# A change to a kernel

A Trainium2 kernel in Tile. Each change is traced through the code before it is run; then its result is given, and at the end why.

## The inputs

From the reference program:

~~~python
D_MODEL = 1024
BATCH = 1
SEQ = 512
DEPTH = 2
DEC_BATCH = 1
DEC_SEQ = 512
PAST_LEN = 128
N_MIXERS = 2
N_FGROUPS = 8
F_GROUP = D_MODEL // N_FGROUPS
HEAD_DIM = 128
N_HEADS = D_MODEL // HEAD_DIM
N_KV_HEADS = 2
KV_GROUP = N_HEADS // N_KV_HEADS
QKV_DIM = (N_HEADS + 2 * N_KV_HEADS) * HEAD_DIM
AXIS_DIM = HEAD_DIM // 2
ROPE_THETA = 10000.0
GRID_W = 64
Q_BLOCK = 128
D_FF = 4 * D_MODEL
EPS = 1e-6
kernel_name = "fourier_gqa_axial_hybrid_encoder"
_drawn_inputs = setup_inputs
def setup_inputs(seed: int = 0) -> dict:
    key = jax.random.key(seed)
    ks = jax.random.split(key, 16)
    n_a = (DEPTH + N_MIXERS - 1) // N_MIXERS
    n_b = DEPTH // N_MIXERS
    f32 = jnp.float32
    def w(k, shape, fan_in):
        return jax.random.normal(k, shape, f32) * (fan_in ** -0.5)
    def gain(k, shape):
        return 1.0 + 0.02 * jax.random.normal(k, shape, f32)
    return {
        "x_prompt": jax.random.normal(ks[0], (BATCH, SEQ, D_MODEL), f32),
        "x_sample": jax.random.normal(ks[1], (DEC_BATCH, DEC_SEQ, D_MODEL), f32),
        "fourier_norm": gain(ks[2], (n_a, D_MODEL)),
        "fourier_w_out": w(ks[3], (n_a, D_MODEL, D_MODEL), D_MODEL),
        "attn_norm": gain(ks[4], (n_b, D_MODEL)),
        "attn_w_qkv": w(ks[5], (n_b, D_MODEL, QKV_DIM), D_MODEL),
        "attn_q_norm": gain(ks[6], (n_b, HEAD_DIM)),
        "attn_k_norm": gain(ks[7], (n_b, HEAD_DIM)),
        "attn_w_o": w(ks[8], (n_b, N_HEADS * HEAD_DIM, D_MODEL), N_HEADS * HEAD_DIM),
        "mlp_norm": gain(ks[9], (DEPTH, D_MODEL)),
        "mlp_w_up": w(ks[10], (DEPTH, D_MODEL, D_FF), D_MODEL),
        "mlp_w_down": w(ks[11], (DEPTH, D_FF, D_MODEL), D_FF),
        "final_norm": gain(ks[12], (D_MODEL,)),
    }
def setup_inputs(seed=0):
    import zlib
    import numpy as np
    out = dict(_drawn_inputs(seed))
    spreads = {}
    factors = {'fourier_norm': 4.252,
     'attn_norm': 8.0,
     'attn_q_norm': 8.0,
     'attn_k_norm': 8.0,
     'final_norm': 2.895}
    for name, (base, spread) in spreads.items():
        noise = np.random.default_rng([zlib.crc32(name.encode()), seed]).standard_normal(out[name].shape)
        drawn = base * np.exp(spread * noise) if base else spread * noise
        out[name] = __import__('jax').numpy.asarray(drawn.astype(out[name].dtype))
    for name, factor in factors.items():
        out[name] = (out[name] * factor).astype(out[name].dtype)
    return out
~~~

## The kernel

This version passes the check below.

~~~python
import math
from contextlib import ExitStack
import numpy as np
import concourse.bass as bass
import concourse.tile as tile
from concourse import mybir
from concourse._compat import with_exitstack
from concourse.masks import make_identity
F32 = mybir.dt.float32
F32R = mybir.dt.float32r
BF16 = mybir.dt.bfloat16
AF = mybir.ActivationFunctionType
ALU = mybir.AluOpType
AX = mybir.AxisListType
P = 128
D = 1024
S = 512
NSEQ = 2
NT = S // P
KC = D // P
DFF = 4096
NF = DFF // P
NH = 8
NKV = 2
HD = 128
EPS = 1e-6
GRID_W = 64
ROPE_THETA = 10000.0
FG = 2
@with_exitstack
def trunk_kernel(ctx, tc, x_in, y_out, dcos, dsin, feat, rope, gfour, gcol, grow, gfin,
                 w_four, w_nyq, w_qkv, w_o, w_up, w_down):
    nc = tc.nc
    ctx.enter_context(nc.allow_low_precision(reason="operands split into float32r halves"))
    cons = ctx.enter_context(tc.tile_pool(name="cons", bufs=1))
    rawp = ctx.enter_context(tc.tile_pool(name="rawp", bufs=3))
    wp = ctx.enter_context(tc.tile_pool(name="wp", bufs=6))
    act = ctx.enter_context(tc.tile_pool(name="act", bufs=32))
    tmp = ctx.enter_context(tc.tile_pool(name="tmp", bufs=7))
    sm = ctx.enter_context(tc.tile_pool(name="sm", bufs=24))
    psp = ctx.enter_context(tc.tile_pool(name="psp", bufs=8, space=bass.MemoryType.PSUM))
    drm = ctx.enter_context(tc.tile_pool(name="drm", bufs=1, space=bass.MemoryType.DRAM))
    n_ = [0]
    def nm(s):
        n_[0] += 1
        return f"{s}_{n_[0]}"
    def slot(shape, dt):
        return act.tile(shape, dt, tag="u4", name=nm("u"))
    def tm(shape=(P, 512), dt=F32):
        return tmp.tile(list(shape), dt, tag="t2", name=nm("t"))
    def small(n=4):
        return sm.tile([P, n], F32, tag="s", name=nm("s"), padded_shape=[P, 8])
    def ps():
        return psp.tile([P, 512], F32, tag="ps", name=nm("ps"))
    def f32(ap):
        return ap.bitcast(F32)
    def mm3(out, lh, ll, rh, rl, first, last):
        nc.tensor.matmul(out, lh, rh, start=first, stop=False)
        nc.tensor.matmul(out, lh, rl, start=False, stop=False)
        nc.tensor.matmul(out, ll, rh, start=False, stop=last)
    def split(dst_hi, dst_lo, src):
        nc.scalar.copy(dst_hi, src)
        nc.vector.tensor_sub(dst_lo, src, f32(dst_hi))
    def split_scaled(dst_hi, dst_lo, src, scale):
        nc.scalar.activation(dst_hi, src, AF.Copy, scale=scale)
        nc.vector.scalar_tensor_tensor(dst_lo, src, scale, f32(dst_hi), ALU.mult, ALU.subtract)
    def load_w(src):
        raw = rawp.tile([P, 1024], F32, tag="raw", name=nm("raw"))
        nc.sync.dma_start(raw, src)
        w = wp.tile([P, 2, 1024], F32R, tag="w", name=nm("w"))
        split(w[:, 0], w[:, 1], raw)
        return w
    def sumsq(xt, out):
        junk = tm((P, 1024), BF16)
        nc.scalar.activation(junk, xt, AF.Square, accum_out=out)
    def rsqrt(out, ss, n, inv):
        v, s, t = small(n), small(n), small(n)
        nc.vector.tensor_scalar(v[:, :n], ss, inv, EPS, ALU.mult, ALU.add)
        nc.scalar.activation(s[:, :n], v[:, :n], AF.Sqrt)
        r = small(n)
        nc.vector.reciprocal(r[:, :n], s[:, :n])
        nc.vector.tensor_mul(t[:, :n], r[:, :n], r[:, :n])
        nc.vector.tensor_mul(t[:, :n], t[:, :n], v[:, :n])
        nc.vector.tensor_scalar(t[:, :n], t[:, :n], -0.5, 1.5, ALU.mult, ALU.add)
        nc.vector.tensor_mul(out, r[:, :n], t[:, :n])
    xa = {}
    def load_x(q, t):
        xa[q, t] = slot([P, D], F32)
        nc.sync.dma_start(xa[q, t], x_in[q][t * P : (t + 1) * P, :])
    def table(src, n):
        raw = rawp.tile([P, n], F32, tag="raw", name=nm("raw"))
        nc.sync.dma_start(raw, src)
        return raw
    gr = slot([P, D], F32)
    nc.sync.dma_start(gr, gfour.to_broadcast([P, D]))
    for t in range(2):
        load_x(0, t)
    raw = table(dcos, 3 * 258)
    tabs = [slot([P, D], F32R) for _ in range(2)]
    cosT = [t[:, :516].rearrange("p (a b) -> p a b", a=2) for t in tabs]
    for c in range(2):
        split(cosT[c][:, 0], cosT[c][:, 1], raw[:, c * 258 : (c + 1) * 258])
    altT = tabs[0][0:1, 516:774]
    nc.scalar.copy(altT, raw[0:1, 516:774])
    for t in range(2, NT):
        load_x(0, t)
    raw = table(dsin, 512)
    sinT = slot([P, 2, 512], F32R)
    split(sinT[:, 0], sinT[:, 1], raw)
    raw = table(feat, 846)
    fslot = slot([P, D], F32R)
    ft = fslot[:, :512].rearrange("p (a b) -> p a b", a=2)
    split(ft[:, 0], ft[:, 1], raw[:, :256])
    nyqT = fslot[0:8, 512:1024]
    nc.scalar.copy(nyqT, raw[0:8, 334:846])
    pickT = tabs[1][:, 516:594]
    nc.scalar.copy(pickT, raw[:, 256:334])
    gc = cons.tile([P, 3 * KC], F32, name="gc")
    nc.sync.dma_start(gc, gcol)
    for t in range(NT):
        load_x(1, t)
    ident = cons.tile([P, P], F32, name="ident")
    make_identity(nc, ident)
    mask = cons.tile([P, 1], F32, name="mask")
    nc.vector.memset(mask, 1.0)
    nc.vector.memset(mask[0:1, :], 0.0)
    ee, oo, ny = {}, {}, {}
    def front(q, c):
        ss, r = small(2), small(2)
        pm = []
        for i in range(2):
            xt = xa[q, 2 * c + i]
            sumsq(xt, ss[:, i : i + 1])
            xg = slot([P, D], F32)
            (nc.gpsimd if i else nc.vector).tensor_mul(xg, xt, gr)
            p, m = tm(), tm()
            nc.vector.tensor_add(p, xg[:, :512], xg[:, 512:])
            nc.vector.tensor_sub(m, xg[:, :512], xg[:, 512:])
            pm.append((p, m))
        rsqrt(r[:, :2], ss[:, :2], 2, 1.0 / D)
        (p1, m1), (p2, m2) = pm
        nc.scalar.activation(p1, p1, AF.Copy, scale=r[:, 0:1])
        nc.scalar.activation(m1, m1, AF.Copy, scale=r[:, 0:1])
        n32 = sm.tile([P, 16], F32, tag="n32", name=nm("n32"), bufs=2)
        n = sm.tile([P, 2, 16], F32R, tag="ny", name=nm("ny"), bufs=4)
        for k, op in ((0, ALU.add), (1, ALU.subtract)):
            nc.vector.scalar_tensor_tensor(n32[:, 8 * k : 8 * k + 8], m2[:, 0:512:64], r[:, 1:2],
                                           m1[:, 0:512:64], ALU.mult, op)
        split(n[:, 0], n[:, 1], n32)
        nc.vector.scalar_tensor_tensor(m2, m2, r[:, 1:2], m1, ALU.mult, ALU.subtract)
        if c == 0:
            nc.vector.scalar_tensor_tensor(m2[0:1, :], p2[0:1, :], r[0:1, 1:2], p1[0:1, :],
                                           ALU.mult, ALU.subtract)
        nc.vector.scalar_tensor_tensor(p2, p2, r[:, 1:2], p1, ALU.mult, ALU.add)
        e, o = slot([P, 2, 512], F32R), slot([P, 2, 512], F32R)
        split(e[:, 0], e[:, 1], p2)
        split(o[:, 0], o[:, 1], m2)
        ee[q, c], oo[q, c], ny[q, c] = e, o, n
    def seq_even(o, lh0, lh1, alt):
        for c in range(2):
            mm3(o, lh0[c], lh1[c], cosT[c][:, 0], cosT[c][:, 1], c == 0, False)
        nc.tensor.matmul(o, alt[0], altT, start=False, stop=False)
        nc.tensor.matmul(o, alt[1], altT, start=False, stop=True)
    def seq_nyq(q):
        o = ps()
        seq_even(o[0:8, :258], [ny[q, c][:, 0, 0:8] for c in range(2)],
                 [ny[q, c][:, 1, 0:8] for c in range(2)],
                 [ny[q, 0][0:1, i, 8:16] for i in range(2)])
        an = slot([P, 2, 258], F32R)
        split(an[0:8, 0], an[0:8, 1], o[0:8, :258])
        return an
    def seq_stage(q, j):
        js = slice(j * P, (j + 1) * P)
        o, v = ps(), ps()
        seq_even(o[:, :258], [ee[q, c][:, 0, js] for c in range(2)],
                 [ee[q, c][:, 1, js] for c in range(2)],
                 [oo[q, 0][0:1, i, js] for i in range(2)])
        for c in range(2):
            cs = slice(c * 256, (c + 1) * 256)
            mm3(v[:, :256], oo[q, c][:, 0, js], oo[q, c][:, 1, js],
                sinT[:, 0, cs], sinT[:, 1, cs], c == 0, c == 1)
        a, b = slot([P, 2, 258], F32R), tm((P, 2, 256), F32R)
        split(a[:, 0], a[:, 1], o[:, :258])
        split(b[:, 0], b[:, 1], v[:, :256])
        return a, b
    u256 = cons.tile([P, 4, 2, 34], F32R, name="u256")
    nc.gpsimd.memset(f32(u256), 0.0)
    n256 = cons.tile([72, 34], F32R, name="n256")
    nc.gpsimd.memset(f32(n256), 0.0)
    uv, un = {}, {}
    def feat_stage(q, j, a, b, an, en):
        u, v = ps(), ps()
        mm3(u[:, :258], ft[:, 0, 0:P], ft[:, 1, 0:P], a[:, 0], a[:, 1], True, False)
        nyt = nyqT[:, j * P : (j + 1) * P]
        nc.tensor.matmul(u[:, :258], nyt, an[0:8, 0], start=False, stop=False)
        nc.tensor.matmul(u[:, :258], nyt, an[0:8, 1], start=False, stop=True)
        mm3(v[:, :256], ft[:, 0, P:], ft[:, 1, P:], b[:, 0], b[:, 1], True, True)
        ent = pickT[:, 6 - 2 * j : 78 - 2 * j]
        nc.tensor.matmul(en[0:72, :258], ent, a[:, 0], start=j == 0, stop=False)
        nc.tensor.matmul(en[0:72, :258], ent, a[:, 1], start=False, stop=j == 3)
        t = slot([P, 2, 512], F32R)
        split(t[:, 0, 0:256], t[:, 1, 0:256], u[:, :256])
        split(u256[:, j, 0, 32 * q : 32 * q + 1], u256[:, j, 1, 32 * q : 32 * q + 1], u[:, 256:257])
        split(t[:, 0, 256:], t[:, 1, 256:], v[:, :256])
        uv[q, j] = t
    def nyq_out(q, en):
        t = slot([P, 256], F32R)
        for d, src in ((t[0:72], en[0:72, :256]), (n256[:, 32 * q : 32 * q + 1], en[0:72, 256:257])):
            nc.scalar.copy(d, src)
            nc.vector.tensor_sub(d[64:72], src[64:72], f32(d[64:72]))
        un[q] = t
    for q in range(NSEQ):
        for c in range(2):
            front(q, c)
    for q in range(NSEQ):
        an, en, prev = seq_nyq(q), ps(), None
        for j in range(4):
            ab = seq_stage(q, j)
            if prev is not None:
                feat_stage(q, j - 1, *prev, an, en)
            prev = ab
        feat_stage(q, 3, *prev, an, en)
        nyq_out(q, en)
    def load_fold(j, op):
        ra = rawp.tile([P, 1024], F32, tag="raw", name=nm("raw"))
        rb = rawp.tile([P, 1024], F32, tag="raw", name=nm("raw"))
        nc.sync.dma_start(ra, w_four[0, j])
        nc.sync.dma_start(rb, w_four[1, j])
        nc.gpsimd.tensor_tensor(ra, ra, rb, op)
        return ra
    def product(o, lhs, ws, extra=None):
        for k in range(4):
            (lh, ll), (wh, wl) = lhs[k], ws[k]
            a, b = k == 0, k == 3 and extra is None
            for l, w, first, last in ((lh, wh, a, False), (lh, wl, False, False), (ll, wh, False, b)):
                for i in range(2):
                    nc.tensor.matmul(o[i], l, w[:, i * 512 : (i + 1) * 512], start=first, stop=last)
        if extra is not None:
            for i in range(2):
                nc.tensor.matmul(o[i], extra[0], extra[1][:, i * 512 : (i + 1) * 512],
                                 start=False, stop=True)
    we, wo = [], []
    for j in range(4):
        ra = load_fold(j, ALU.add)
        w = wp.tile([P, 2, 1024], F32R, tag="w", name=nm("w"))
        split(w[:, 0], w[:, 1], ra)
        we.append((w[:, 0], w[:, 1]))
    ra = rawp.tile([P, 1024], F32, tag="raw", name=nm("raw"))
    rb = rawp.tile([P, 1024], F32, tag="raw", name=nm("raw"))
    nc.sync.dma_start(ra[0:72], w_nyq[0])
    nc.sync.dma_start(rb[0:72], w_nyq[1])
    nc.gpsimd.tensor_sub(ra[0:72], ra[0:72], rb[0:72])
    wn = wp.tile([P, 2, 1024], F32R, tag="w", name=nm("w"))[0:72, 0]
    nc.scalar.copy(wn, ra[0:72])
    nc.vector.tensor_sub(wn[32:64], ra[32:64], f32(wn[32:64]))
    for j in range(4):
        ra = load_fold(j, ALU.subtract)
        wh, wl = slot([P, 1024], F32R), slot([P, 1024], F32R)
        split(wh, wl, ra)
        wo.append((wh, wl))
    for q in range(NSEQ):
        for i in range(2):
            o = (ps(), ps())
            ns = slice(i * P, (i + 1) * P)
            product(o, [(uv[q, k][:, 0, ns], uv[q, k][:, 1, ns]) for k in range(4)], we,
                    (un[q][0:72, ns], wn))
            xe, xo = xa[q, 2 * i], xa[q, 2 * i + 1]
            for h in range(2):
                sl = slice(h * 512, (h + 1) * 512)
                nc.vector.tensor_add(xe[:, sl], o[h], xe[:, sl])
                if i == 0:
                    nc.vector.scalar_tensor_tensor(xo[:, sl], o[h], mask, xo[:, sl],
                                                   ALU.mult, ALU.add)
                else:
                    nc.vector.tensor_add(xo[:, sl], o[h], xo[:, sl])
    o = (ps(), ps())
    product((o[0][0:34], o[1][0:34]), [(u256[:, k, 0], u256[:, k, 1]) for k in range(4)], we, (n256, wn))
    for q in range(NSEQ):
        for h in range(2):
            sl = slice(h * 512, (h + 1) * 512)
            nc.vector.tensor_add(xa[q, 1][0:1, sl], o[h][32 * q : 32 * q + 1, :], xa[q, 1][0:1, sl])
    for q in range(NSEQ):
        for i in range(2):
            o = (ps(), ps())
            ns = slice(256 + i * P, 256 + (i + 1) * P)
            product(o, [(uv[q, k][:, 0, ns], uv[q, k][:, 1, ns]) for k in range(4)], wo)
            xe, xo = xa[q, 2 * i], xa[q, 2 * i + 1]
            for h in range(2):
                sl = slice(h * 512, (h + 1) * 512)
                nc.vector.tensor_add(xe[:, sl], o[h], xe[:, sl])
                nc.vector.tensor_sub(xo[:, sl], xo[:, sl], o[h])
    def proj_acc(parts, ws, cols):
        o = (ps(), ps())
        n = len(parts)
        for k in range(n):
            hi, lo = parts[k][:, 0, cols], parts[k][:, 1, cols]
            w = ws[k]
            a, b = k == 0, k == n - 1
            nc.tensor.matmul(o[0], hi, w[:, 0, 0:512], start=a, stop=False)
            nc.tensor.matmul(o[1], hi, w[:, 0, 512:1024], start=a, stop=False)
            nc.tensor.matmul(o[0], hi, w[:, 1, 0:512], start=False, stop=False)
            nc.tensor.matmul(o[1], hi, w[:, 1, 512:1024], start=False, stop=False)
            nc.tensor.matmul(o[0], lo, w[:, 0, 0:512], start=False, stop=b)
            nc.tensor.matmul(o[1], lo, w[:, 0, 512:1024], start=False, stop=b)
        return o
    def out_proj(src, w_ap, q, t, kh, ws):
        o = proj_acc([src[q, 4 * kh + k] for k in range(4)], ws, slice(t * P, (t + 1) * P))
        for i in range(2):
            sl = slice(i * 512, (i + 1) * 512)
            nc.vector.tensor_add(xa[q, t][:, sl], o[i], xa[q, t][:, sl])
    def make_hT(q, g0):
        tiles = []
        for k in range(KC):
            pt = ps()
            for t in range(NT):
                nc.tensor.transpose(pt[:, t * P : (t + 1) * P],
                                    xa[q, t][:, k * P : (k + 1) * P], ident)
            h = slot([P, 2, 512], F32R)
            split_scaled(h[:, 0], h[:, 1], pt, gc[:, g0 + k : g0 + k + 1])
            tiles.append(h)
        return tiles
    def stats(q):
        ss = small(NT)
        for t in range(NT):
            sumsq(xa[q, t], ss[:, t : t + 1])
        return ss
    def rms2(q):
        ss, v, r = stats(q), small(NT), sm.tile([P, NT], F32, tag="r2", name=nm("r2"), bufs=4)
        nc.vector.tensor_scalar(v[:, :NT], ss[:, :NT], 1.0 / D, EPS, ALU.mult, ALU.add)
        nc.vector.reciprocal(r, v[:, :NT])
        return r
    def mlp(l, hT, r2):
        def up(fc):
            w = load_w(w_up[l, fc])
            o = (ps(), ps())
            for k in range(KC):
                wh, wl = w[:, 0, k * P : (k + 1) * P], w[:, 1, k * P : (k + 1) * P]
                a, b = k == 0, k == KC - 1
                for q in range(NSEQ):
                    nc.tensor.matmul(o[q], wh, hT[q][k][:, 0], start=a, stop=False)
                    nc.tensor.matmul(o[q], wh, hT[q][k][:, 1], start=False, stop=False)
                for q in range(NSEQ):
                    nc.tensor.matmul(o[q], wl, hT[q][k][:, 0], start=False, stop=b)
            res = []
            for q in range(NSEQ):
                r, a = tm(), tm()
                nc.scalar.activation(r, o[q], AF.Relu)
                nc.vector.tensor_mul(a, r, r)
                t = slot([P, 2, 512], F32R)
                split(t[:, 0], t[:, 1], a)
                res.append(t)
            return res
        def down(g, ats, last):
            ws = [load_w(w_down[l, g * FG + i]) for i in range(FG)]
            for q in range(NSEQ):
                for t in range(NT):
                    o = proj_acc([ats[i][q] for i in range(FG)], ws, slice(t * P, (t + 1) * P))
                    for i in range(2):
                        sl = slice(i * 512, (i + 1) * 512)
                        nc.vector.scalar_tensor_tensor(
                            xa[q, t][:, sl], o[i], r2[q][:, t : t + 1], xa[q, t][:, sl],
                            ALU.mult, ALU.add)
                    if last is not None:
                        last(q, t)
        pend = None
        for g in range(NF // FG):
            ats = [up(g * FG + i) for i in range(FG)]
            if pend is not None:
                down(g - 1, pend, None)
            pend = ats
        return lambda last: down(NF // FG - 1, pend, last)
    hT = [make_hT(0, 0), make_hT(1, 0)]
    r2 = [rms2(0), rms2(1)]
    fin = mlp(0, hT, r2)
    park = drm.tile([NSEQ, NT, P, D], F32, name="park")
    def parked(q, t):
        nc.sync.dma_start(park[q, t], xa[q, t])
    fin(parked)
    hT = [make_hT(0, KC), make_hT(1, KC)]
    rs = []
    for q in range(NSEQ):
        ss = stats(q)
        r = sm.tile([P, NT], F32, tag="rs", name=nm("rs"), bufs=2)
        rsqrt(r, ss[:, :NT], NT, 1.0 / D)
        rs.append(r)
    gb = tm((P, 4, HD))
    nc.sync.dma_start(gb, grow.to_broadcast([P, 4, HD]) if hasattr(grow, "to_broadcast") else grow)
    rraw = rawp.tile([P, 2, NT, HD], F32, tag="raw", name=nm("raw"))
    nc.sync.dma_start(rraw, rope)
    rt = {}
    for which, sc in (("q", HD ** -0.5), ("k", 1.0)):
        r = slot([P, 2, NT, HD], F32)
        gi = 0 if which == "q" else 2
        for i in range(2):
            for t in range(NT):
                nc.vector.scalar_tensor_tensor(r[:, i, t], rraw[:, i, t], sc, gb[:, gi + i],
                                               ALU.mult, ALU.mult)
        rt[which] = r
    def qkv(cg, q, t, ws):
        o = ps()
        cols = slice(t * P, (t + 1) * P)
        for k in range(KC):
            w = ws[k // 2]
            c = (k % 2) * 512
            mm3(o, hT[q][k][:, 0, cols], hT[q][k][:, 1, cols],
                w[:, 0, c : c + 512], w[:, 1, c : c + 512], k == 0, k == KC - 1)
        return o
    def norm_rope(raw, nh, table, t, outs):
        ss, r = small(nh), small(nh)
        junk = tm((P, nh * HD), BF16)
        for h in range(nh):
            nc.scalar.activation(junk[:, h * HD : (h + 1) * HD], raw[:, h * HD : (h + 1) * HD],
                                 AF.Square, accum_out=ss[:, h : h + 1])
        rsqrt(r[:, :nh], ss[:, :nh], nh, 1.0 / HD)
        t1, t2 = tm((P, nh * HD)), tm((P, nh * HD))
        for h in range(nh):
            hsl = slice(h * HD, (h + 1) * HD)
            nc.vector.scalar_tensor_tensor(t1[:, hsl], raw[:, hsl], r[:, h : h + 1],
                                           table[:, 0, t], ALU.mult, ALU.mult)
            rv = raw[:, hsl].rearrange("p (a b c) -> p a b c", a=2, b=2)
            tv = t2[:, hsl].rearrange("p (a b c) -> p a b c", a=2, b=2)
            sv = table[:, 1, t].rearrange("p (a b c) -> p a b c", a=2, b=2)
            for b in range(2):
                nc.vector.scalar_tensor_tensor(tv[:, :, b], rv[:, :, 1 - b], r[:, h : h + 1],
                                               sv[:, :, b], ALU.mult, ALU.mult)
        for dst, h0, n in outs:
            sl = slice(h0 * HD, (h0 + n) * HD)
            nc.vector.tensor_add(dst, t1[:, sl], t2[:, sl])
    vt, kr, kT, qr = {}, {}, {}, {}
    for cg in (2, 0, 1):
        ws = [load_w(w_qkv[cg, u]) for u in range(4)]
        for q in range(NSEQ):
            if cg == 2:
                vt[q] = (slot([P, NT, 256], F32R), slot([P, NT, 256], F32R))
                kr[q] = slot([P, NT, 256], F32)
            else:
                for i in range(2):
                    qr[q, 2 * cg + i] = slot([P, NT, 256], F32)
            for t in range(NT):
                o = qkv(cg, q, t, ws)
                r = rs[q][:, t : t + 1]
                if cg == 2:
                    raw = tm((P, 256))
                    nc.scalar.activation(raw, o[:, :256], AF.Copy, scale=r)
                    split_scaled(vt[q][0][:, t], vt[q][1][:, t], o[:, 256:], r)
                    norm_rope(raw, NKV, rt["k"], t, [(kr[q][:, t], 0, 2)])
                else:
                    raw = tm()
                    nc.scalar.activation(raw, o, AF.Copy, scale=r)
                    norm_rope(raw, 4, rt["q"], t,
                              [(qr[q, 2 * cg + i][:, t], 2 * i, 2) for i in range(2)])
            if cg == 2:
                for h in range(NKV):
                    pt = ps()
                    for t in range(NT):
                        nc.tensor.transpose(pt[:, t * P : (t + 1) * P],
                                            kr[q][:, t, h * HD : (h + 1) * HD], ident)
                    kk = slot([P, 2, 512], F32R)
                    split(kk[:, 0], kk[:, 1], pt)
                    kT[q, h] = kk
    oT = {}
    def transpose_q(q, h):
        pt = ps()
        c = (h % 2) * HD
        for t in range(NT):
            nc.tensor.transpose(pt[:, t * P : (t + 1) * P], qr[q, h // 2][:, t, c : c + HD], ident)
        qT = slot([P, 2, 512], F32R)
        split(qT[:, 0], qT[:, 1], pt)
        return qT
    def scores(q, h, qT, t):
        kk = kT[q, h // 4]
        s = ps()
        cols = slice(t * P, (t + 1) * P)
        mm3(s, qT[:, 0, cols], qT[:, 1, cols], kk[:, 0], kk[:, 1], True, True)
        m, sm_ = small(1), small(1)
        nc.vector.tensor_reduce(m[:, :1], s, AX.X, ALU.max, negate=True)
        p = tm()
        nc.scalar.activation(p, s, AF.Exp, bias=m[:, :1], accum_out=sm_[:, :1])
        nc.vector.reciprocal(sm_[:, :1], sm_[:, :1])
        nc.gpsimd.tensor_scalar(p, p, sm_[:, :1], 1.0, ALU.mult, ALU.mult)
        return p
    def transpose_p(probs, sc):
        pt = ps()
        for t in range(NT):
            nc.tensor.transpose(pt[:, t * P : (t + 1) * P], probs[t][:, sc * P : (sc + 1) * P], ident)
        k = slot([P, 2, 512], F32R)
        split(k[:, 0], k[:, 1], pt)
        return k
    def values(q, h, pts):
        o = ps()
        c = (h // 4) * HD
        for sc in range(NT):
            vh, vl = vt[q][0][:, sc, c : c + HD], vt[q][1][:, sc, c : c + HD]
            mm3(o, vh, vl, pts[sc][:, 0], pts[sc][:, 1], sc == 0, sc == NT - 1)
        t = slot([P, 2, 512], F32R)
        split(t[:, 0], t[:, 1], o)
        oT[q, h] = t
    heads = [(q, h) for q in range(NSEQ) for h in range(NH)]
    qT = transpose_q(*heads[0])
    probs = None
    for n in range(len(heads) + 1):
        pts, nxt = [], []
        for t in range(NT):
            if probs is not None:
                pts.append(transpose_p(probs, t))
            if n < len(heads):
                nxt.append(scores(*heads[n], qT, t))
        if n + 1 < len(heads):
            qT = transpose_q(*heads[n + 1])
        if probs is not None:
            values(*heads[n - 1], pts)
        probs = nxt
    for kh in range(2):
        ws = [load_w(w_o[4 * kh + k]) for k in range(4)]
        for q in range(NSEQ):
            for t in range(NT):
                if kh == 0:
                    xa[q, t] = slot([P, D], F32)
                    nc.sync.dma_start(xa[q, t], park[q, t])
                out_proj(oT, w_o, q, t, kh, ws)
    hT = [make_hT(0, 2 * KC), make_hT(1, 2 * KC)]
    r2 = [rms2(0), rms2(1)]
    fin = mlp(1, hT, r2)
    gf = rawp.tile([P, D], F32, tag="raw", name="gf")
    nc.sync.dma_start(gf, gfin.to_broadcast([P, D]))
    def finish(q, t):
        ss, r = small(1), small(1)
        sumsq(xa[q, t], ss[:, :1])
        rsqrt(r[:, :1], ss[:, :1], 1, 1.0 / D)
        y = slot([P, D], F32)
        nc.vector.scalar_tensor_tensor(y, xa[q, t], r[:, :1], gf, ALU.mult, ALU.mult)
        nc.sync.dma_start(y_out[q][t * P : (t + 1) * P, :], y)
    fin(finish)
TOK = np.concatenate([np.arange(128), [256], np.arange(511, 384, -1),
                      np.arange(128, 256), np.arange(384, 256, -1)])
_D0 = np.arange(8)[:, None] * 128
FEA = np.concatenate([(_D0 + np.arange(64)).reshape(-1),
                      (_D0 + np.concatenate([[64], np.arange(127, 64, -1)])).reshape(-1)])
def _constants():
    f = np.float32
    s = np.arange(256)[:, None]
    n = np.arange(258)[None, :]
    ang = 2.0 * np.pi * ((s * n) % S) / S
    even, odd = (n % 2 == 0) * 1.0, (n % 2 == 1) * 1.0
    co = np.cos(ang)
    co[0] = even[0]
    co[:, 257] = 0.0
    alt = np.zeros((P, 258))
    alt[0, :257] = -odd[0, :257]
    dcos = np.concatenate([co[:P], co[P:], alt], axis=1).astype(f)
    si = np.sin(ang[:, :256])
    si[0] = 0.0
    dsin = np.concatenate([si[:P], si[P:]], axis=1).astype(f)
    d = np.arange(64)[:, None]
    e = np.arange(64)[None, :]
    a2 = 2.0 * np.pi * ((d * e) % P) / P
    norm = 1.0 / math.sqrt(S * P)
    c2, s2 = np.cos(a2), np.sin(a2)
    c2[0] = (e[0] % 2 == 0) * 1.0
    c2[:, 0] = (d[:, 0] % 2 == 0) * 1.0
    feat = np.zeros((P, 846))
    for g in range(2):
        sl = slice(64 * g, 64 * g + 64)
        feat[sl, 64 * g : 64 * g + 64] = c2 * norm
        feat[sl, P + 64 * g : P + 64 * g + 64] = s2 * norm
        for r in (0, 32, 64):
            feat[sl, 256 + 6 + g + r] = (d[:, 0] % 2) * norm
        for j in range(4):
            c0 = 334 + j * P + 64 * g
            feat[2 * j + g, c0 : c0 + 64] = (e[0] % 2) * norm
    feat = feat.astype(f)
    row = np.repeat(np.arange(S // GRID_W, dtype=f), GRID_W)
    col = np.tile(np.arange(GRID_W, dtype=f), S // GRID_W)
    inv = (f(ROPE_THETA) ** (-np.arange(0, HD // 2, 2, dtype=f) / f(HD // 2))).astype(f)
    ar, ac = row[:, None] * inv[None, :], col[:, None] * inv[None, :]
    c = np.concatenate([np.cos(ar), np.cos(ar), np.cos(ac), np.cos(ac)], axis=1).astype(f)
    sn = np.concatenate([-np.sin(ar), np.sin(ar), -np.sin(ac), np.sin(ac)], axis=1).astype(f)
    rope = np.stack([c, sn])[:, TOK].reshape(2, NT, P, HD).transpose(2, 0, 1, 3)
    return dcos, dsin, feat, np.ascontiguousarray(rope)
def kernel(**inputs):
    import concourse.bacc as _bacc
    import concourse.tile as _tile
    from concourse.bass_utils import run_bass_kernel_spmd as _run
    i = {k: np.asarray(v) for k, v in inputs.items()}
    dcos, dsin, feat, rope = _constants()
    def cols(g):
        return g[FEA].reshape(KC, P).T
    def rows(x):
        return x.reshape(S, D)[TOK][:, FEA]
    swap = np.arange(HD).reshape(2, 2, 32)[:, ::-1].reshape(HD)
    qg, kg = i["attn_q_norm"][0], i["attn_k_norm"][0]
    wf = i["fourier_w_out"][0][:, FEA]
    arrays = {
        "x0": rows(i["x_prompt"]),
        "x1": rows(i["x_sample"]),
        "dcos": dcos,
        "dsin": dsin,
        "feat": feat,
        "rope": rope,
        "gfour": i["fourier_norm"][:, FEA],
        "gcol": np.concatenate([cols(i["mlp_norm"][0]), cols(i["attn_norm"][0]),
                                cols(i["mlp_norm"][1])], axis=1),
        "grow": np.stack([qg, qg[swap], kg, kg[swap]])[None],
        "gfin": i["final_norm"][None, FEA],
        "w_four": wf[FEA].reshape(2, 4, P, D),
        "w_nyq": np.stack([np.tile(wf[0::P], (9, 1)), np.tile(wf[64::P], (9, 1))]),
        "w_qkv": i["attn_w_qkv"][0][FEA].reshape(4, 2, P, 3, 512).transpose(3, 0, 2, 1, 4).reshape(3, 4, P, 1024),
        "w_o": i["attn_w_o"][0][:, FEA].reshape(KC, P, D),
        "w_up": i["mlp_w_up"][:, FEA].reshape(2, KC, P, NF, P).transpose(0, 3, 2, 1, 4).reshape(2, NF, P, 1024),
        "w_down": i["mlp_w_down"][:, :, FEA].reshape(2, NF, P, D),
    }
    arrays = {k: np.ascontiguousarray(v) for k, v in arrays.items()}
    nc = _bacc.Bacc("TRN2", target_bir_lowering=False, num_devices=1)
    ap = {k: nc.dram_tensor(k, v.shape, mybir.dt.from_np(v.dtype), kind="ExternalInput").ap()
          for k, v in arrays.items()}
    outs = [nc.dram_tensor(f"y{q}", (S, D), F32, kind="ExternalOutput").ap() for q in range(2)]
    with _tile.TileContext(nc) as tc:
        trunk_kernel(tc, [ap["x0"], ap["x1"]], outs, ap["dcos"], ap["dsin"], ap["feat"], ap["rope"],
                     ap["gfour"], ap["gcol"], ap["grow"], ap["gfin"], ap["w_four"], ap["w_nyq"],
                     ap["w_qkv"],
                     ap["w_o"], ap["w_up"], ap["w_down"])
    r = _run(nc, [arrays], core_ids=[0])
    ys = []
    for q in range(NSEQ):
        y = np.empty((S, D), np.float32)
        y[np.ix_(TOK, FEA)] = r.results[0][f"y{q}"]
        ys.append(y.reshape(1, S, D))
    return tuple(ys)
~~~

## The check

Each version is built for the chip and then run in the instruction-level simulator with its race detector on. The run must end, and the outputs must be finite and agree with the reference within bounds. A version can fail by a data race, a semaphore race, a deadlock, NaN or inf, wrong values, a read of memory that it has not written, or a refusal by the build. The simulator fills memory that was never written with NaN and refuses most reads of bytes that still belong to an earlier tile. Tile gives a tile its slot at its first write; tiles of one tag take their slots in the order in which the code first writes them, while other ready work may be reordered; a deadlock over slots is found when the kernel is built.

## Change 1, to the kernel above

~~~diff
--- before.py
+++ after.py
@@ -58,9 +58,9 @@
         nc.tensor.matmul(out, lh, rh, start=first, stop=False)
         nc.tensor.matmul(out, lh, rl, start=False, stop=False)
         nc.tensor.matmul(out, ll, rh, start=False, stop=last)
-    def split(dst_hi, dst_lo, src):
+    def split(dst_hi, dst_lo, src, eng=nc.vector):
         nc.scalar.copy(dst_hi, src)
-        nc.vector.tensor_sub(dst_lo, src, f32(dst_hi))
+        eng.tensor_sub(dst_lo, src, f32(dst_hi))
     def split_scaled(dst_hi, dst_lo, src, scale):
         nc.scalar.activation(dst_hi, src, AF.Copy, scale=scale)
         nc.vector.scalar_tensor_tensor(dst_lo, src, scale, f32(dst_hi), ALU.mult, ALU.subtract)
@@ -74,15 +74,19 @@
         junk = tm((P, 1024), BF16)
         nc.scalar.activation(junk, xt, AF.Square, accum_out=out)
     def rsqrt(out, ss, n, inv):
-        v, s, t = small(n), small(n), small(n)
-        nc.vector.tensor_scalar(v[:, :n], ss, inv, EPS, ALU.mult, ALU.add)
-        nc.scalar.activation(s[:, :n], v[:, :n], AF.Sqrt)
-        r = small(n)
-        nc.vector.reciprocal(r[:, :n], s[:, :n])
-        nc.vector.tensor_mul(t[:, :n], r[:, :n], r[:, :n])
-        nc.vector.tensor_mul(t[:, :n], t[:, :n], v[:, :n])
-        nc.vector.tensor_scalar(t[:, :n], t[:, :n], -0.5, 1.5, ALU.mult, ALU.add)
-        nc.vector.tensor_mul(out, r[:, :n], t[:, :n])
+        for step in rsqrt_steps(out, ss, n, inv):
+            step()
+    def rsqrt_steps(out, ss, n, inv):
+        v, s, t, r = [small(n)[:, :n] for _ in range(4)]
+        return [
+            lambda: nc.vector.tensor_scalar(v, ss, inv, EPS, ALU.mult, ALU.add),
+            lambda: nc.scalar.activation(s, v, AF.Sqrt),
+            lambda: nc.vector.reciprocal(r, s),
+            lambda: nc.vector.tensor_mul(t, r, r),
+            lambda: nc.vector.tensor_mul(t, t, v),
+            lambda: nc.vector.tensor_scalar(t, t, -0.5, 1.5, ALU.mult, ALU.add),
+            lambda: nc.vector.tensor_mul(out, r, t),
+        ]
     xa = {}
     def load_x(q, t):
         xa[q, t] = slot([P, D], F32)
@@ -91,102 +95,116 @@
         raw = rawp.tile([P, n], F32, tag="raw", name=nm("raw"))
         nc.sync.dma_start(raw, src)
         return raw
-    gr = slot([P, D], F32)
-    nc.sync.dma_start(gr, gfour.to_broadcast([P, D]))
-    for t in range(2):
-        load_x(0, t)
-    raw = table(dcos, 3 * 258)
-    tabs = [slot([P, D], F32R) for _ in range(2)]
-    cosT = [t[:, :516].rearrange("p (a b) -> p a b", a=2) for t in tabs]
-    for c in range(2):
-        split(cosT[c][:, 0], cosT[c][:, 1], raw[:, c * 258 : (c + 1) * 258])
-    altT = tabs[0][0:1, 516:774]
-    nc.scalar.copy(altT, raw[0:1, 516:774])
-    for t in range(2, NT):
-        load_x(0, t)
-    raw = table(dsin, 512)
-    sinT = slot([P, 2, 512], F32R)
-    split(sinT[:, 0], sinT[:, 1], raw)
-    raw = table(feat, 846)
-    fslot = slot([P, D], F32R)
-    ft = fslot[:, :512].rearrange("p (a b) -> p a b", a=2)
-    split(ft[:, 0], ft[:, 1], raw[:, :256])
-    nyqT = fslot[0:8, 512:1024]
-    nc.scalar.copy(nyqT, raw[0:8, 334:846])
-    pickT = tabs[1][:, 516:594]
-    nc.scalar.copy(pickT, raw[:, 256:334])
-    gc = cons.tile([P, 3 * KC], F32, name="gc")
-    nc.sync.dma_start(gc, gcol)
-    for t in range(NT):
-        load_x(1, t)
-    ident = cons.tile([P, P], F32, name="ident")
-    make_identity(nc, ident)
+    def w_pair(src, n):
+        a = rawp.tile([P, D], F32, tag="raw", name=nm("raw"))
+        b = slot([P, D], F32)
+        nc.sync.dma_start(a[:n], src[0])
+        nc.sync.dma_start(b[:n], src[1])
+        return a, b
+    def begin():
+        load_x(0, 0)
+        gr = slot([P, D], F32)
+        nc.sync.dma_start(gr, gfour.to_broadcast([P, D]))
+        load_x(0, 1)
+        rcos = table(dcos, 3 * 258)
+        load_x(0, 2)
+        load_x(0, 3)
+        rsin = table(dsin, 512)
+        rft = table(feat, 846)
+        gc = cons.tile([P, 3 * KC], F32, name="gc")
+        nc.sync.dma_start(gc, gcol)
+        return gr, rcos, rsin, rft, gc
+    one = small(1)
+    nc.vector.memset(one[:, :1], 1.0)
+    nc.scalar.activation(one[:, :1], one[:, :1], AF.Sqrt)
     mask = cons.tile([P, 1], F32, name="mask")
     nc.vector.memset(mask, 1.0)
     nc.vector.memset(mask[0:1, :], 0.0)
+    u256 = cons.tile([P, 4, 2, 34], F32R, name="u256")
+    nc.gpsimd.memset(f32(u256), 0.0)
+    n256 = cons.tile([72, 34], F32R, name="n256")
+    nc.gpsimd.memset(f32(n256), 0.0)
+    ident = cons.tile([P, P], F32, name="ident")
+    make_identity(nc, ident)
+    gr, rcos, rsin, rft, gc = begin()
+    tabs = [slot([P, D], F32R) for _ in range(2)]
+    cosT = [t[:, :516].rearrange("p (a b) -> p a b", a=2) for t in tabs]
+    altT = tabs[0][0:1, 516:774]
+    pickT = tabs[1][:, 516:594]
+    sinT = slot([P, 2, 512], F32R)
+    fslot = slot([P, D], F32R)
+    ft = fslot[:, :512].rearrange("p (a b) -> p a b", a=2)
+    nyqT = fslot[0:8, 512:1024]
+    def table_cos():
+        for c in range(2):
+            split(cosT[c][:, 0], cosT[c][:, 1], rcos[:, c * 258 : (c + 1) * 258])
+        nc.scalar.copy(altT, rcos[0:1, 516:774])
+    def table_rest():
+        split(sinT[:, 0], sinT[:, 1], rsin, nc.gpsimd)
+        split(ft[:, 0], ft[:, 1], rft[:, :256], nc.gpsimd)
+        nc.scalar.copy(nyqT, rft[0:8, 334:846])
+        nc.scalar.copy(pickT, rft[:, 256:334])
     ee, oo, ny = {}, {}, {}
-    def front(q, c):
-        ss, r = small(2), small(2)
-        pm = []
+    def front(q, c, engs, lo_eng, fill=()):
+        fill = list(fill)
+        ss, xg, r = small(2), [], small(2)
         for i in range(2):
             xt = xa[q, 2 * c + i]
             sumsq(xt, ss[:, i : i + 1])
-            xg = slot([P, D], F32)
-            (nc.gpsimd if i else nc.vector).tensor_mul(xg, xt, gr)
-            p, m = tm(), tm()
-            nc.vector.tensor_add(p, xg[:, :512], xg[:, 512:])
-            nc.vector.tensor_sub(m, xg[:, :512], xg[:, 512:])
-            pm.append((p, m))
-        rsqrt(r[:, :2], ss[:, :2], 2, 1.0 / D)
-        (p1, m1), (p2, m2) = pm
+            xg.append(slot([P, D], F32))
+            engs[i].tensor_mul(xg[i], xt, gr)
+        p1, m1, p2, m2 = tm(), tm(), tm(), tm()
+        nc.vector.tensor_add(p1, xg[0][:, :512], xg[0][:, 512:])
+        nc.vector.tensor_sub(m1, xg[0][:, :512], xg[0][:, 512:])
+        steps = rsqrt_steps(r[:, :2], ss[:, :2], 2, 1.0 / D)
+        steps[0]()
+        steps[1]()
+        for f in fill:
+            f()
+        steps[2]()
+        steps[3]()
+        steps[4]()
+        nc.vector.tensor_sub(m2, xg[1][:, :512], xg[1][:, 512:])
+        steps[5]()
+        steps[6]()
+        nc.vector.tensor_add(p2, xg[1][:, :512], xg[1][:, 512:])
+        nc.scalar.activation(m1, m1, AF.Copy, scale=r[:, 0:1])
         nc.scalar.activation(p1, p1, AF.Copy, scale=r[:, 0:1])
-        nc.scalar.activation(m1, m1, AF.Copy, scale=r[:, 0:1])
         n32 = sm.tile([P, 16], F32, tag="n32", name=nm("n32"), bufs=2)
         n = sm.tile([P, 2, 16], F32R, tag="ny", name=nm("ny"), bufs=4)
         for k, op in ((0, ALU.add), (1, ALU.subtract)):
             nc.vector.scalar_tensor_tensor(n32[:, 8 * k : 8 * k + 8], m2[:, 0:512:64], r[:, 1:2],
                                            m1[:, 0:512:64], ALU.mult, op)
-        split(n[:, 0], n[:, 1], n32)
         nc.vector.scalar_tensor_tensor(m2, m2, r[:, 1:2], m1, ALU.mult, ALU.subtract)
         if c == 0:
             nc.vector.scalar_tensor_tensor(m2[0:1, :], p2[0:1, :], r[0:1, 1:2], p1[0:1, :],
                                            ALU.mult, ALU.subtract)
         nc.vector.scalar_tensor_tensor(p2, p2, r[:, 1:2], p1, ALU.mult, ALU.add)
+        split(n[:, 0], n[:, 1], n32)
         e, o = slot([P, 2, 512], F32R), slot([P, 2, 512], F32R)
-        split(e[:, 0], e[:, 1], p2)
-        split(o[:, 0], o[:, 1], m2)
+        split(o[:, 0], o[:, 1], m2, lo_eng)
+        split(e[:, 0], e[:, 1], p2, lo_eng)
         ee[q, c], oo[q, c], ny[q, c] = e, o, n
-    def seq_even(o, lh0, lh1, alt):
-        for c in range(2):
-            mm3(o, lh0[c], lh1[c], cosT[c][:, 0], cosT[c][:, 1], c == 0, False)
-        nc.tensor.matmul(o, alt[0], altT, start=False, stop=False)
-        nc.tensor.matmul(o, alt[1], altT, start=False, stop=True)
-    def seq_nyq(q):
-        o = ps()
-        seq_even(o[0:8, :258], [ny[q, c][:, 0, 0:8] for c in range(2)],
-                 [ny[q, c][:, 1, 0:8] for c in range(2)],
-                 [ny[q, 0][0:1, i, 8:16] for i in range(2)])
-        an = slot([P, 2, 258], F32R)
-        split(an[0:8, 0], an[0:8, 1], o[0:8, :258])
-        return an
-    def seq_stage(q, j):
+    def seq_even(o, lhs, alt, c):
+        mm3(o, lhs[0], lhs[1], cosT[c][:, 0], cosT[c][:, 1], c == 0, c == 1)
+        if c == 0:
+            nc.tensor.matmul(o, alt[0], altT, start=False, stop=False)
+            nc.tensor.matmul(o, alt[1], altT, start=False, stop=False)
+    def seq_nyq(q, c, o):
+        seq_even(o[0:8, :258], [ny[q, c][:, i, 0:8] for i in range(2)],
+                 [ny[q, 0][0:1, i, 8:16] for i in range(2)], c)
+    def seq_part(q, j, c, o, v):
         js = slice(j * P, (j + 1) * P)
-        o, v = ps(), ps()
-        seq_even(o[:, :258], [ee[q, c][:, 0, js] for c in range(2)],
-                 [ee[q, c][:, 1, js] for c in range(2)],
-                 [oo[q, 0][0:1, i, js] for i in range(2)])
-        for c in range(2):
-            cs = slice(c * 256, (c + 1) * 256)
-            mm3(v[:, :256], oo[q, c][:, 0, js], oo[q, c][:, 1, js],
-                sinT[:, 0, cs], sinT[:, 1, cs], c == 0, c == 1)
+        seq_even(o[:, :258], [ee[q, c][:, i, js] for i in range(2)],
+                 [oo[q, 0][0:1, i, js] for i in range(2)], c)
+        cs = slice(c * 256, (c + 1) * 256)
+        mm3(v[:, :256], oo[q, c][:, 0, js], oo[q, c][:, 1, js],
+            sinT[:, 0, cs], sinT[:, 1, cs], c == 0, c == 1)
+    def seq_evac(o, v):
         a, b = slot([P, 2, 258], F32R), tm((P, 2, 256), F32R)
         split(a[:, 0], a[:, 1], o[:, :258])
         split(b[:, 0], b[:, 1], v[:, :256])
         return a, b
-    u256 = cons.tile([P, 4, 2, 34], F32R, name="u256")
-    nc.gpsimd.memset(f32(u256), 0.0)
-    n256 = cons.tile([72, 34], F32R, name="n256")
-    nc.gpsimd.memset(f32(n256), 0.0)
     uv, un = {}, {}
     def feat_stage(q, j, a, b, an, en):
         u, v = ps(), ps()
@@ -209,25 +227,50 @@
             nc.scalar.copy(d, src)
             nc.vector.tensor_sub(d[64:72], src[64:72], f32(d[64:72]))
         un[q] = t
-    for q in range(NSEQ):
-        for c in range(2):
-            front(q, c)
-    for q in range(NSEQ):
-        an, en, prev = seq_nyq(q), ps(), None
+    def transform(q, between=lambda j: None, mid=lambda: None):
+        on, ov = ps(), [(ps(), ps()) for _ in range(3)]
+        seq_nyq(q, 0, on)
+        for j in range(3):
+            seq_part(q, j, 0, *ov[j])
+        mid()
+        en = ps()
+        seq_nyq(q, 1, on)
+        an = slot([P, 2, 258], F32R)
+        split(an[0:8, 0], an[0:8, 1], on[0:8, :258])
+        prev = None
         for j in range(4):
-            ab = seq_stage(q, j)
+            if j == 3:
+                ov.append((ps(), ps()))
+                seq_part(q, j, 0, *ov[j])
+            seq_part(q, j, 1, *ov[j])
+            ab = seq_evac(*ov[j])
             if prev is not None:
                 feat_stage(q, j - 1, *prev, an, en)
             prev = ab
+            between(j)
         feat_stage(q, 3, *prev, an, en)
         nyq_out(q, en)
-    def load_fold(j, op):
-        ra = rawp.tile([P, 1024], F32, tag="raw", name=nm("raw"))
-        rb = rawp.tile([P, 1024], F32, tag="raw", name=nm("raw"))
-        nc.sync.dma_start(ra, w_four[0, j])
-        nc.sync.dma_start(rb, w_four[1, j])
-        nc.gpsimd.tensor_tensor(ra, ra, rb, op)
-        return ra
+    we, wo = [], []
+    def fold(j, a, b):
+        e = slot([P, D], F32)
+        nc.vector.tensor_add(e, a, b)
+        nc.gpsimd.tensor_sub(a, a, b)
+        w = wp.tile([P, 2, 1024], F32R, tag="w", name=nm("w"))
+        split(w[:, 0], w[:, 1], e)
+        we.append((w[:, 0], w[:, 1]))
+        if j < 2:
+            w = wp.tile([P, 2, 1024], F32R, tag="w", name=nm("w"))
+            hi, lo = w[:, 0], w[:, 1]
+        else:
+            hi, lo = slot([P, 1024], F32R), slot([P, 1024], F32R)
+        split(hi, lo, a, nc.gpsimd)
+        wo.append((hi, lo))
+    def fold_nyq(a, b):
+        wn = slot([P, 1024], F32R)[0:72]
+        nc.vector.tensor_sub(a[0:72], a[0:72], b[0:72])
+        nc.scalar.copy(wn, a[0:72])
+        nc.vector.tensor_sub(wn[32:64], a[32:64], f32(wn[32:64]))
+        return wn
     def product(o, lhs, ws, extra=None):
         for k in range(4):
             (lh, ll), (wh, wl) = lhs[k], ws[k]
@@ -239,56 +282,67 @@
             for i in range(2):
                 nc.tensor.matmul(o[i], extra[0], extra[1][:, i * 512 : (i + 1) * 512],
                                  start=False, stop=True)
-    we, wo = [], []
-    for j in range(4):
-        ra = load_fold(j, ALU.add)
-        w = wp.tile([P, 2, 1024], F32R, tag="w", name=nm("w"))
-        split(w[:, 0], w[:, 1], ra)
-        we.append((w[:, 0], w[:, 1]))
-    ra = rawp.tile([P, 1024], F32, tag="raw", name=nm("raw"))
-    rb = rawp.tile([P, 1024], F32, tag="raw", name=nm("raw"))
-    nc.sync.dma_start(ra[0:72], w_nyq[0])
-    nc.sync.dma_start(rb[0:72], w_nyq[1])
-    nc.gpsimd.tensor_sub(ra[0:72], ra[0:72], rb[0:72])
-    wn = wp.tile([P, 2, 1024], F32R, tag="w", name=nm("w"))[0:72, 0]
-    nc.scalar.copy(wn, ra[0:72])
-    nc.vector.tensor_sub(wn[32:64], ra[32:64], f32(wn[32:64]))
-    for j in range(4):
-        ra = load_fold(j, ALU.subtract)
-        wh, wl = slot([P, 1024], F32R), slot([P, 1024], F32R)
-        split(wh, wl, ra)
-        wo.append((wh, wl))
-    for q in range(NSEQ):
-        for i in range(2):
-            o = (ps(), ps())
-            ns = slice(i * P, (i + 1) * P)
-            product(o, [(uv[q, k][:, 0, ns], uv[q, k][:, 1, ns]) for k in range(4)], we,
-                    (un[q][0:72, ns], wn))
-            xe, xo = xa[q, 2 * i], xa[q, 2 * i + 1]
+    def even_out(q, i):
+        o = (ps(), ps())
+        ns = slice(i * P, (i + 1) * P)
+        product(o, [(uv[q, k][:, 0, ns], uv[q, k][:, 1, ns]) for k in range(4)], we,
+                (un[q][0:72, ns], wn))
+        xe, xo = xa[q, 2 * i], xa[q, 2 * i + 1]
+        for h in range(2):
+            sl = slice(h * 512, (h + 1) * 512)
+            nc.vector.tensor_add(xe[:, sl], o[h], xe[:, sl])
+            if i == 0:
+                nc.vector.scalar_tensor_tensor(xo[:, sl], o[h], mask, xo[:, sl], ALU.mult, ALU.add)
+            else:
+                nc.vector.tensor_add(xo[:, sl], o[h], xo[:, sl])
+    def row256_out():
+        o = (ps(), ps())
+        product((o[0][0:34], o[1][0:34]), [(u256[:, k, 0], u256[:, k, 1]) for k in range(4)], we, (n256, wn))
+        for q in range(NSEQ):
             for h in range(2):
                 sl = slice(h * 512, (h + 1) * 512)
-                nc.vector.tensor_add(xe[:, sl], o[h], xe[:, sl])
-                if i == 0:
-                    nc.vector.scalar_tensor_tensor(xo[:, sl], o[h], mask, xo[:, sl],
-                                                   ALU.mult, ALU.add)
-                else:
-                    nc.vector.tensor_add(xo[:, sl], o[h], xo[:, sl])
-    o = (ps(), ps())
-    product((o[0][0:34], o[1][0:34]), [(u256[:, k, 0], u256[:, k, 1]) for k in range(4)], we, (n256, wn))
-    for q in range(NSEQ):
+                nc.vector.tensor_add(xa[q, 1][0:1, sl], o[h][32 * q : 32 * q + 1, :], xa[q, 1][0:1, sl])
+    def odd_out(q, i):
+        o = (ps(), ps())
+        ns = slice(256 + i * P, 256 + (i + 1) * P)
+        product(o, [(uv[q, k][:, 0, ns], uv[q, k][:, 1, ns]) for k in range(4)], wo)
+        xe, xo = xa[q, 2 * i], xa[q, 2 * i + 1]
         for h in range(2):
             sl = slice(h * 512, (h + 1) * 512)
-            nc.vector.tensor_add(xa[q, 1][0:1, sl], o[h][32 * q : 32 * q + 1, :], xa[q, 1][0:1, sl])
-    for q in range(NSEQ):
-        for i in range(2):
-            o = (ps(), ps())
-            ns = slice(256 + i * P, 256 + (i + 1) * P)
-            product(o, [(uv[q, k][:, 0, ns], uv[q, k][:, 1, ns]) for k in range(4)], wo)
-            xe, xo = xa[q, 2 * i], xa[q, 2 * i + 1]
-            for h in range(2):
-                sl = slice(h * 512, (h + 1) * 512)
-                nc.vector.tensor_add(xe[:, sl], o[h], xe[:, sl])
-                nc.vector.tensor_sub(xo[:, sl], xo[:, sl], o[h])
+            nc.vector.tensor_add(xe[:, sl], o[h], xe[:, sl])
+            nc.vector.tensor_sub(xo[:, sl], xo[:, sl], o[h])
+    ET = mybir.EngineType
+    with tc.manual_schedule(engines={ET.PE, ET.Activation, ET.DVE, ET.Pool, ET.SP}):
+        pairs = []
+        front(0, 0, (nc.vector, nc.gpsimd), nc.vector, [table_cos])
+        table_rest()
+        def mid():
+            for j in range(2):
+                pairs.append(w_pair(w_four[:, j], P))
+            front(0, 1, (nc.vector, nc.gpsimd), nc.vector)
+        def between(j):
+            fold(j, *pairs[j])
+            if j < 2:
+                pairs.append(w_pair(w_four[:, j + 2], P))
+                load_x(1, j)
+            if j == 2:
+                pairs.append(w_pair(w_nyq, 72))
+                for t in range(2, NT):
+                    load_x(1, t)
+        transform(0, between, mid)
+        wn = fold_nyq(*pairs[4])
+        even_out(0, 0)
+        front(1, 0, (nc.vector, nc.gpsimd), nc.gpsimd)
+        even_out(0, 1)
+        odd_out(0, 0)
+        front(1, 1, (nc.vector, nc.gpsimd), nc.gpsimd)
+        odd_out(0, 1)
+        transform(1)
+        even_out(1, 0)
+        even_out(1, 1)
+        row256_out()
+        odd_out(1, 0)
+        odd_out(1, 1)
     def proj_acc(parts, ws, cols):
         o = (ps(), ps())
         n = len(parts)
~~~

### Trace

1. The diff, in order.
 - `split` gains `eng`. `rsqrt` becomes `rsqrt_steps`, seven lambdas over four `small` tiles of tag `s`.
 - `w_pair` loads one half into tag `raw` and the other into tag `u4`. `begin` issues x, gr, the three tables and gc.
 - The Sqrt on `one`, mask, u256, n256 and ident move forward. `table_cos` and `table_rest` split the tables, the latter with GpSimd.
 - `front` takes engines and `fill`, reorders m2 and p2, and delays the split of n.
 - `seq_even` works one c at a time; `seq_part` and `seq_evac` replace `seq_stage`.
 - `transform` holds up to seven PSUM accumulators across `mid()`.
 - `fold` and `fold_nyq` replace the weight loops. `wn` moves to `u4`, and wo[0:2] move to tag `w`.
 - The outputs become functions, run under `tc.manual_schedule` on five engines.

2. `split` and GpSimd operands. Could GpSimd meet PSUM, which the Trainium skill's PSUM page forbids? `table_rest` passes rsin and rft[:, :256], both `raw`. `front` passes m2 and p2 from `tmp`. `fold` passes `a`, a `raw` tile. The PSUM sources, among them `o[:, :258]`, `v[:, :256]`, `u[:, :256]` and `on[0:8, :258]`, use the default `nc.vector`. All GpSimd operands are SBUF. They are elementwise on equal partitions, so no Q7 core reads another core's output.

3. `rsqrt_steps`. The order is v, s=sqrt(v), r=1/s, t=r*r, t*v, -0.5t+1.5, out=r*t, as before. In `front`, steps 0 and 1 run, then `fill`, then steps 2 to 4, m2, 5, 6, p2. Are m2 or p2 read before being written? Both subtraction and addition stand before `m2[:, 0:512:64]` and `p2[0:1, :]`. The closures bind per call. Tag `s` has 24 slots, and a front uses six.

4. `front` values. n32 reads m2 and m1 before m2 is overwritten, and m1 has been scaled by r[:, 0:1]. The split of n comes after m2 changes, but its source is n32. Row 0 of m2 for c == 0 reads p2 before p2's own update. The same values result.

5. PSUM groups. For c=0, `mm3(..., c == 0, c == 1)` starts the group, and the two alt matmuls add with stop False. For c=1, start is False and the last matmul has stop True. Does another group's start clear the bits between them? Each of on, ov[j][0] and ov[j][1] is a `[P, 512]` F32 tile, one full bank of 2 KiB, and the zero region is that bank. `mid` writes no PSUM. The partial sums survive.

6. PSUM slots, 8. Before `mid`: on plus three pairs is 7. Then the split of on frees one. At j=0, ov[0] is evacuated, leaving 4 live. At j=1, ov[1] is evacuated (2 live), and feat_stage(0) takes u, v and en, making 5. At j=2, ov[2] goes, leaving en plus the new u and v. At j=3, a new pair makes at most 5. Products use 2. No wait is unmet.

7. Is `en` valid? It is first written in feat_stage(0) with `start=j == 0`, over columns :258 and rows 0:72, and `nyq_out` reads only those columns. In feat_stage, ft and pickT come from `table_rest`, issued before `transform(0)`. cosT and altT come from `table_cos` inside front(0, 0). sinT precedes the first `seq_part`.

8. Tag `raw`, 3 slots. rcos, rsin and rft fill all three, and their readers all precede `mid`. `mid` loads pairs 0 and 1. between(0) folds 0, freeing one, and loads pair 2; between(1) folds 1 and loads pair 3; between(2) folds 2 and loads pair 4; between(3) folds 3. At most 2 are live. `pairs[3]` was appended at j=1, and `pairs[4]` at j=2, before `fold_nyq(*pairs[4])`. Each index exists.

9. Tag `w`, 6 slots. Each we takes one, total 4; wo[0] and wo[1] take 2. The total is exactly 6, and `wn` takes none. Does anyone need a seventh before odd_out(1, 1)? The next `tag="w"` is `load_w` in `mlp`, after the last reader in program order. It closes.

10. Tag `u4`, 32 slots, counted in program order.
 - begin: four x and gr, 5; tabs, sinT, fslot, 9; front(0,0) leaves e and o, 11.
 - mid: two b tiles, 13; front(0,1) touches 15 and leaves 15; an, 16.
 - j=0: a0, 17; fold's e, 18, then e and b0 go, 16; b2 and x(1,0), 18.
 - j=1: a1 and uv0, 20, minus a0, 19; after fold 18; b3 and x(1,1), 20.
 - j=2: a2 and uv1 less a1, 21; fold peaks at 22 and leaves 22; b4 and two x, 25.
 - j=3: a3 and uv2 reach 27, though ee and oo of q=0 have had their last reader; after fold(3), about 23; feat, un and wn end at 23.
 - front(1,0) leaves 25, front(1,1) peaks at 27. odd_out(0,1) then frees uv of q=0, un[0] having gone at even_out(0,1), and transform(1) stays below 30.
 The peak of the part counted here is below 32.

11. Correction to step 8: between(2) holds pairs 3 and 4, still 2, so the bound stands.

12. Could the fixed order on five engines close a cycle? In program order every slot request is met by frees already issued (steps 6, 8, 9, 10), and each data wait points backwards. SP loads such as `w_pair` in between(1) wait on fold(0), whose own loads were issued earlier in `mid`. Tag `t2` has 7: a front holds p1, m1, p2, m2 plus junk; the stages hold two b tiles. No cycle appears.

13. `fold`. DVE reads a and b into e; GpSimd then overwrites a. That is a write after a read on another engine, which the tile history tracks. The odd fold a-b and even fold a+b match `load_fold`. In `w_pair(w_four[:, j], P)`, src[0] and src[1] are `w_four[0, j]` and `w_four[1, j]`. For nyq, 72 rows are loaded and only [0:72] is read.

14. Output order. xa[0, *] is updated after front(0, *) has read it. row256_out follows both transforms, so u256 columns 0 and 32 and both n256 columns are written; the remaining columns hold the early memset zeros. Adding row 256 before the odd part only reorders a sum. x(1,0) to x(1,3) are loaded before front(1, *).

15. Weighing. The riskiest access is the group held open in seven banks across `mid`, closed by one tile per bank and `c == 0` alone giving start. Next is the exact fill of six `w` slots, closed by `wn` in `u4`. The remaining doubt is the behaviour of `manual_schedule`, whose lines are not printed. The forecast is that the version will pass.

Verdict before the run: it passes the check (chance of passing: 84 in 100).

### Result

The version passed the check.

## Why change 1 passed

A near version read memory that it had not written, or went out of bounds:

~~~text
RuntimeError: Attempt to read data for sbuf tensor u_12_113 (id: 22) accessed memory that's uninitialized
~~~

From that version to this one:

~~~diff
--- before.py
+++ after.py
@@ -316,6 +316,6 @@
         pairs = []
         front(0, 0, (nc.vector, nc.gpsimd), nc.vector, [table_cos])
+        table_rest()
         def mid():
-            table_rest()
             for j in range(2):
                 pairs.append(w_pair(w_four[:, j], P))
~~~

The order of first write and first read of `sinT` is the place most easily broken. `transform(0, between, mid)` runs `seq_part(q, j, 0, *ov[j])` for j = 0, 1, 2 before `mid()`. Each call multiplies by `sinT[:, 0, cs]` and `sinT[:, 1, cs]`. Only `split(sinT[:, 0], sinT[:, 1], rsin, nc.gpsimd)` in `table_rest` writes those bytes. Here `table_rest()` stands between `front(0, 0, ...)` and `transform`, so the write precedes the read in program order and Tile makes the matmuls wait for it.

The near version called `table_rest()` as the first line of `mid`, after those three reads. Its message names `u_12_113`. Counting `nm` calls gives `s_1` for `one`, 2 to 9 for the tiles of `begin`, `u_10` and `u_11` for `tabs`, then `u_12` for `sinT`, so the tensor is pinned by its name.

The rule is that a dependency tracker orders a read only after writes already issued. It rests on the code's order together with the message. `ft`, `nyqT` and `pickT` were not exposed even there, since `feat_stage` first runs after `mid()`. `cosT` and `altT` are written by `table_cos` inside `front(0, 0, ...)`.

The other tight counts hold: 7 of 8 PSUM slots before `mid()`, and exactly 6 of 6 `w` slots.

On a chip. No chip run of this version is shown, and a pass in the simulator leaves that open.

The trace in hindsight. The forecast was right. Step 7 decided it: "sinT precedes the first `seq_part`", though it did not single this out as the riskiest access.

Step 1 is false in saying that the Sqrt on `one` moves forward: the earlier kernel has no `one`, so that activation is new, and only mask, u256, n256 and ident move.

Step 10 is false in "front(1,1) peaks at 27": from 25 tiles `un[0]` is freed, leaving 24, and two `xg` make 26.

Step 14 is false for q = 0 in "Adding row 256 before the odd part": `odd_out(0, 0)` now precedes `row256_out()`. For q = 1 row 256 still comes first. The sum is only reordered.

Step 15 left `manual_schedule` open as unprinted; the pass settles that it builds and runs here without deadlock, in the simulator. Step 12 rested on the same unprinted behaviour.

To carry over. When a restructure moves table preparation into a callback, list every read issued before the callback runs and check that each table's writer stands earlier in program order.
